# A change to a kernel

A Trainium2 kernel in raw Bass. Each change is traced through the code before it is run; then its result is given, and at the end why.

## The inputs

From the reference program:

~~~python
D_MODEL = 1024
BATCH = 1
SEQ = 256
DEPTH = 1
D_MIX = D_MODEL
D_S5 = D_MIX // 2
S5_GROUP = 16
N_S5_GROUPS = D_S5 // S5_GROUP
S5_STATE = 64
D_GDN = D_MIX - D_S5
GDN_HEAD_DIM = 128
N_GDN_HEADS = D_GDN // GDN_HEAD_DIM
CONV_WIDTH = 4
CHUNK = 64
D_IN = D_S5 + 4 * D_GDN + 2 * N_GDN_HEADS
N_EXPERT_GROUPS = 4
EXPERTS_PER_GROUP = 8
N_EXPERTS = N_EXPERT_GROUPS * EXPERTS_PER_GROUP
TOP_K_IN_GROUP = 2
D_EXPERT = D_MODEL // 4
N_MOD = 6
EPS = 1e-6
DEPTH_2 = 4
N_MIXERS = 3
N_A = (DEPTH_2 + 2) // 3
N_B = (DEPTH_2 + 1) // 3
N_C = DEPTH_2 // 3
D_FF = 2816
NEG_INF = -1e30
HEADS_A = 16
HEAD_DIM_A = D_MODEL // HEADS_A
LEFT_CHUNKS = 8
BAND = (LEFT_CHUNKS + 1) * CHUNK
REL_CLIP = 128
GMLP_CHUNK = 128
D_GATE = D_MODEL
GMLP_GROUPS = 8
GMLP_GROUP_DIM = D_GATE // GMLP_GROUPS
HEADS_C = 8
HEAD_DIM_C = D_MODEL // (2 * HEADS_C)
Q_BLOCK = 128
_drawn_inputs = setup_inputs
def setup_inputs(seed=0):
    out = dict(first_inputs(seed))
    for name, value in second_inputs(seed + 1).items():
        if name != "x":
            out[name + "_2"] = value
    return out
def setup_inputs(seed=0):
    import zlib
    import numpy as np
    out = dict(_drawn_inputs(seed))
    spreads = {}
    factors = {'norm1_g': 3.311,
     'lam_re': 64.0,
     's5_b_re': 4.045,
     's5_b_im': 2.887,
     's5_c_re': 3.217,
     's5_c_im': 3.653,
     'b_glu': 41.285,
     'gdn_norm_g': 3.7,
     'b_ln_g_2': 3.595,
     'b_ln_b_2': 3.162,
     'c_lambda_2': 2.888,
     'norm2_g': 5.974}
    for name, (base, spread) in spreads.items():
        noise = np.random.default_rng([zlib.crc32(name.encode()), seed]).standard_normal(out[name].shape)
        drawn = base * np.exp(spread * noise) if base else spread * noise
        out[name] = jnp.asarray(drawn.astype(out[name].dtype))
    for name, factor in factors.items():
        out[name] = (out[name] * factor).astype(out[name].dtype)
    return out
~~~

## The kernel

This version passes the check below. Parts that the changes do not touch are left out, as marked.

~~~python
import math
from contextlib import ExitStack
import numpy as np
import concourse.bass as bass
from concourse import mybir
F32 = mybir.dt.float32
F32R = mybir.dt.float32r
I32 = mybir.dt.int32
ALU = mybir.AluOpType
ACT = mybir.ActivationFunctionType
AX = mybir.AxisListType.X
P = 128
D = 1024
T = 256
KD = D // P
# ... lines 16 to 26 left out
CS5 = D_S5 // P
# ... lines 28 to 31 left out
S5_TILES = 16
# ... lines 33 to 35 left out
COLS = {}
def _cols(spec):
    at = 0
# ... lines 39 to 42 left out
NCOLS = _cols([("lam_re", 16), ("lam_im", 16), ("log_step", 16), ("s5_d", CS5), ("b_glu", CS5),
               ("conv_w", 12 * CONV), ("norm1", KD), ("norm2", KD), ("gdn_g", 1),
               ("subln", 1), ("c", KD), ("dt_bias", TH), ("a_log", TH), ("lam_c", 4), ("b_ada", 4 * KD), ("ln_g", KD), ("ln_b", KD),
               ("c_re", S5_TILES * 32), ("c_im", S5_TILES * 32)])
MATS = {name: i for i, name in enumerate(["ident", "upto", "ones", "flip"] + [f"level{k}" for k in range(LEVELS)])}
def constants():
# ... lines 49 to 56 left out
    k1 = np.arange(T)
    dist = np.abs(q[:, None] + P - k1).astype(np.float32)
    barred = k1 >= ((q[:, None] + P) // 64 + 1) * 64
    alibi = np.where(barred, np.float32(-1e30), -slopes[:, None, None] * dist)
    alibi = np.repeat(alibi, 2, 0).transpose(1, 0, 2)
    shift = [8 * ((g + 1 + d) % N_GROUPS) for d in range(N_GROUPS) for g in range(N_GROUPS)]
# ... lines 63 to 69 stand in the diff
    def __init__(self):
        self.base = {}
        self.order = {}
        self.at = [0, 0, 0]
    def add(self, name, *counts):
        self.base[name] = tuple(self.at)
        self.at = [a + n for a, n in zip(self.at, counts)]
    def add_order(self, name, slots):
        self.order[name] = tuple(slots)
        self.add(name, *(self.order[name].count(s) for s in range(3)))
# ... lines 80 to 83 left out
PLAN.add_order("w_in", (0, 1) * 5)
PLAN.add("w_glu", 0, 0, 1)
# ... lines 86 to 162 left out
def build(nc, a, out):
    ctx = ExitStack()
    sems = {}
    def S(name):
        if name not in sems:
            sems[name] = ctx.enter_context(nc.semaphore(name))
        return sems[name]
    def sb(name, shape, dt=F32):
        return ctx.enter_context(nc.sbuf_tensor(name, shape, dt))
    with ctx:
# ... lines 173 to 184 left out
        act_f = sb("act_f", [P, KD, T])
# ... lines 186 to 191 left out
        gain_row = sb("gain_row", [P, D])[:]
# ... lines 193 to 201 left out
        small = sb("small", [P, 640])
        half = sb("half", [P, 8])
# ... lines 204 to 206 left out
        arena = sb("arena", [P, 16384])
# ... lines 208 to 218 left out
        psum = ctx.enter_context(nc.psum_tensor("psum", [P, 8, 512], F32))
# ... lines 220 to 223 left out
        def col(name, k=0, n=1):
            at = COLS[name][0] + k
            return cols[:, at:at + n]
# ... lines 227 to 236 left out
        def load(sp, s, n, src):
# ... lines 238 to 240 left out
            sp.dma_start(raw[s][:, :k * src.shape[2]].rearrange("p (k n) -> p k n", k=k), src).then_inc(raw_loaded[s], 16)
# ... lines 242 to 246 left out
        def split_lo(dve, s, n):
            dve.wait_ge(hi_ready[s], n + 1)
            dve.tensor_tensor(wlo[s][:], raw[s][:], whi[s][:].bitcast(F32), ALU.subtract).then_inc(lo_ready[s], 1)
# ... lines 250 to 258 left out
        def slab_free(eng, s):
# ... lines 260 to 266 left out
            else:
                l = int(name[-1])
                eng.wait_ge(S("mix_used"), mix_uses(l, j + n_mix(l) * (name[:2] == "wo")))
                return
            eng.wait_ge(S(("half_used", "pass_gu", "pass_down")[part]), last)
# ... lines 272 to 279 left out
        def slab_lo(dve, name, j):
# ... lines 281 to 285 left out
            dve.tensor_tensor(lo, loaded, hi.bitcast(F32), ALU.subtract).then_inc(S("slab_lo"), 1)
# ... lines 287 to 296 left out
        def proj_t(pe, views, bank, act0=None, act_k=KD, m0=0):
# ... lines 298 to 328 left out
        TILES = tuple(range(NT))
# ... lines 330 to 354 left out
        def power(pool, out_ap, ins, sem):
            ins.then_inc(S("pool_step"), 1)
            pool_steps[0] += 1
            pool.wait_ge(S("pool_step"), pool_steps[0])
            pool.tensor_tensor(out_ap, out_ap, half[:, 0:out_ap.shape[1]], ALU.pow).then_inc(sem, 1)
        def rstd(pool, out_ap, in_ap, scale, eps, sem):
            power(pool, out_ap, pool.tensor_scalar(out_ap, in_ap, scale, eps, ALU.mult, ALU.add), sem)
        def rstd_of_halves(pool, out_ap, means, eps, sem):
            power(pool, out_ap, pool.tensor_scalar(out_ap, means[:, 0:1], means[:, 1:2], eps, ALU.add, ALU.add), sem)
        def pre_pool(pool, n, tiles=TILES):
            for t in tiles:
                pool.wait_ge(S("pre_sums"), 2 * NT * n + 2 * t + 2)
                if n:
                    pool.wait_ge(S("normed"), 2 * NT * (n - 1) + 2 * t + 2)
                rstd_of_halves(pool, r_pre[:, t:t + 1], ss_pre[:, 2 * t:2 * t + 2], EPS, S("pre_rstd"))
        PIECES = ((0, 0, 4, 4), (0, 4, 4, 5), (1, 0, 2, 6), (1, 2, 2, 7), (1, 4, 2, 0), (1, 6, 2, 1))
        N_PIECES = len(PIECES)
        def gain_load(pool, n):
            if n > 2:
                pool.wait_ge(S("normed"), 2 * NT * n)
            pool.dma_start(gain_row, a["gains"][n - 2:n - 1, :].to_broadcast([P, D])).then_inc(S("gain_loaded"), 16)
# ... lines 376 to 414 left out
        def pre_rows_dve(dve, n, tiles=TILES):
            for t in tiles:
                dve.wait_ge(S("pre_rstd"), NT * n + t + 1)
                for h in range(2):
                    hs = slice(h * HALF, (h + 1) * HALF)
                    if n == 0:
                        ins = dve.tensor_scalar(normed_rows(n, t)[:, hs], x[:, t, hs], r_pre[:, t:t + 1], None, ALU.mult)
                    elif n == 1:
                        rows_k = x[:, t, :].rearrange("p (d k) -> p k d", k=KD)[:, 4 * h:4 * h + 4, :]
                        ins = dve.tensor_scalar(th_view(normed_rows(n, t)[:, hs]), rows_k, r_pre[:, t:t + 1], None, ALU.mult)
                    else:
                        dve.wait_ge(S("gain_loaded"), 16 * (n - 1))
                        ins = dve.scalar_tensor_tensor(normed_rows(n, t)[:, hs], x[:, t, hs], r_pre[:, t:t + 1], gain_row[:, hs],
# ... lines 428 to 434 left out
        def pre_mod_act(act, n, n_act, n_f, scales, shifts):
            def modulated(q):
                act.wait_ge(S("transposed"), N_PIECES * n + q + 1)
                t, k0, nk, bank = PIECES[q]
# ... lines 439 to 473 left out
        def steps(eng, name):
            count = [0]
            def done(ins):
                ins.then_inc(S(name), 1)
                count[0] += 1
                eng.wait_ge(S(name), count[0])
            return done
        def bc(ap, n):
            return ap.unsqueeze(2).to_broadcast([P, ap.shape[1], n])
# ... lines 483 to 486 left out
        def y_wait(eng, n, t, h):
            l, part = divmod(n, 3)
            if part == 1 and t:
                eng.wait_ge(S("mix_used"), mix_uses(l, n_mix(l) + 2 * h + 1))
            elif part == 1:
                eng.wait_ge(S("y_ready"), 2 + 2 * n + h + 1)
            elif h:
                eng.wait_ge(S("pass_down"), pass_no(2 * l + part // 2, LAST1 if t else LAST0) + 1)
            else:
                eng.wait_ge(S("y_ready"), 2 + 2 * n + t + 1)
# ... lines 497 to 539 left out
        def ff_up(pe, f, n, half):
            i, t = FF_PASSES[n]
            g = pass_no(f, n)
            if i == 0:
                pe.wait_ge(S("act_lo"), act_before(turn_act_index(ff_norm(f))) + 2 * t + half + 1)
# ... lines 545 to 554 left out
            last.then_inc(S("pass_gu" if half else "half_used"), 1)
# ... lines 556 to 561 left out
        def ff_down(pe, f, n):
# ... lines 563 to 569 left out
            for m in range(2):
                for j in range(2):
                    js, ms = slice(j * P, (j + 1) * P), slice(m * 512, (m + 1) * 512)
# ... lines 573 to 717 left out
        def next_lo(dve, name, j, n):
            if j + 2 < n:
                split_lo(dve, *slab_at(name, j + 2))
# ... lines 721 to 723 left out
        def cols_used(eng, name, j):
            s, n = slab_at(name, j)
            eng.wait_ge(slab_used[s], n + 1)
# ... lines 727 to 809 left out
            post_gain(dve, n, 1, 1)
        at = [64]
        def tiny(n):
            at[0] += n
            return small[:, at[0] - n:at[0]]
# ... lines 815 to 821 stand in the diff
        wsmall = sb("wsmall", [P, KD, 44])
        w_router, w_ab = wsmall[:, :, 0:36], wsmall[:, :, 36:44]
        N_ADA, ADA_FIRST = 6 * D // 256, 2 * D // 256
        mod = arena[:, 0:6 * D]
        ada_tiles = [raw[0][:], raw[1][:], raw[2][:], act_f[:].rearrange("p k t -> p (k t)"), scratch[:, 2048:4096],
                     arena[:, 0:2048], arena[:, 3072:5120]]
# ... lines 828 to 833 left out
        def ada_load(sp, j):
# ... lines 835 to 837 left out
            elif j >= ADA_FIRST + 3:
# ... lines 839 to 855 left out
        def ada_dve(dve, done, j):
            dve.wait_ge(S("ada_used"), j + 1)
            sem = S("proj_evac" if j < ADA_FIRST else "ada_evac")
            part, c = divmod(j, D // 256)
            if part in (2, 5):
                dve.wait_ge(S("bias_loaded"), 32)
                row = mod[:, j * 256:(j + 1) * 256]
                dve.tensor_tensor(row, row, ada_bank(j), ALU.add).then_inc(sem, 1)
            else:
                if part < 2:
                    dve.tensor_tensor(diag[:], ada_bank(j).rearrange("p (k n) -> p k n", k=2), rep(ident, 2), ALU.mult).then_inc(sem, 1)
                else:
                    r = slice(32 * c, 32 * c + 32)
                    picked = diag[r].rearrange("p t n -> p (t n)").rearrange("p (k i) -> p k i", k=KD)
                    dve.tensor_tensor(picked, ada_bank(j)[r].rearrange("p (i k) -> p k i", k=KD),
                                      ident[r, r].unsqueeze(1).to_broadcast([32, KD, 32]), ALU.mult).then_inc(sem, 1)
                dve.wait_ge(sem, j + 1 if j < ADA_FIRST else j - ADA_FIRST + 1)
                if part < 2:
                    done(dve.reduce_sum(modc[:, part, 2 * c:2 * c + 2], diag[:], AX))
                else:
                    done(dve.reduce_sum(modc[r, part - 1, :], picked, AX))
        def mod_dve(dve, done, shift, norm):
            for q in (shift, shift + 1):
# ... lines 879 to 886 stand in the diff
        C1 = 6.28125
        def s5_param_act(act):
            act.wait_ge(S("cols_loaded"), 16)
            act.activation(c_act, col("c", 0, KD), ACT.Silu).then_inc(S("s5_act"), 1)
            act.activation(step_s, col("log_step", 0, 16), ACT.Exp).then_inc(S("s5_act"), 1)
            act.wait_ge(S("s5_dve"), S5_DVE["s5_lr"][0])
            act.activation(rad_s, lr_s, ACT.Exp).then_inc(S("s5_act"), 1)
            act.wait_ge(S("s5_dve"), S5_DVE["s5_angle"][0])
            act.activation(sin_s, red_s, ACT.Sin).then_inc(S("s5_act"), 1)
            act.activation(cos_s, k_s, ACT.Sin).then_inc(S("s5_act"), 1)
        def s5_param_dve(dve, done):
# ... lines 898 to 900 left out
            dve.memset(half[:], -0.5).then_inc(S("s5_dve"), 1)
            dve.wait_ge(S("s5_act"), S5_ACT["s5_step"][0])
            dve.tensor_tensor(lr_s, col("lam_re", 0, 16), step_s, ALU.mult).then_inc(S("s5_dve"), 1)
            done(dve.tensor_tensor(th_s, col("lam_im", 0, 16), step_s, ALU.mult))
            done(dve.tensor_scalar(k_s, th_s, 1 / TWO_PI, 12582912.0, ALU.mult, ALU.add))
            done(dve.tensor_scalar(k_s, k_s, 12582912.0, None, ALU.subtract))
            done(dve.scalar_tensor_tensor(red_s, k_s, -C1, th_s, ALU.mult, ALU.add))
            done(dve.scalar_tensor_tensor(red_s, k_s, -(TWO_PI - C1), red_s, ALU.mult, ALU.add))
            done(dve.tensor_scalar(red_s, red_s, 3.1415925, -3.1415925, ALU.min, ALU.max))
            done(dve.tensor_scalar(k_s, red_s, -1.0, None, ALU.mult))
            done(dve.tensor_tensor(k_s, k_s, red_s, ALU.max))
            dve.tensor_scalar(k_s, k_s, -1.0, math.pi / 2, ALU.mult, ALU.add).then_inc(S("s5_dve"), 1)
# ... lines 913 to 918 stand in the diff
            done(dve.tensor_tensor(den_s, lre, lre, ALU.mult))
            done(dve.tensor_tensor(tmp_s, lim, lim, ALU.mult))
            done(dve.tensor_tensor(den_s, den_s, tmp_s, ALU.add))
            done(dve.reciprocal(den_s, den_s))
            done(dve.tensor_tensor(tmp_s, ca_s, lre, ALU.mult))
            done(dve.tensor_tensor(k_s, cb_s, lim, ALU.mult))
            done(dve.tensor_tensor(k_s, k_s, tmp_s, ALU.add))
            done(dve.tensor_tensor(tmp_s, cb_s, lre, ALU.mult))
# ... lines 927 to 971 stand in the diff
        k_t = area(4, 1024).rearrange("p (c t) -> p c t", c=HEADS)
        v_t = scratch[:, 1024:2048].rearrange("p (c t) -> p c t", c=HEADS)
        qkv = [q_t, k_t, v_t]
        PADT = T + CONV - 1
        pads = [scratch[:, 2048 + s * 2 * PADT:2048 + (s + 1) * 2 * PADT].rearrange("p (m t) -> p m t", m=2) for s in range(2)]
        ab_bank = psum[:, 7, 0:16].rearrange("p (t e) -> p t e", t=NT)
        def w_in_pe(pe):
            cols_pe(pe, "w_in", 0, 10, ADA_FIRST, 0)
            pe.wait_ge(S("narrow_loaded"), 32)
            for t in range(NT):
                for k in range(KD):
                    last = pe.matmul(ab_bank[:, t, :], act_f[:, k, t * P:(t + 1) * P], w_ab[:, k, :], start=k == 0, stop=k == KD - 1)
            last.then_inc(S("gates_raw"), 1)
        def w_in_act(act):
            for j in range(10):
                s = j % 2
                cols_used(act, "w_in", j)
                bank = psum[:, 4 + s, :].rearrange("p (m t) -> p m t", m=2)
                if j < 2:
                    act.activation(u[:, 2 * j:2 * j + 2, :], bank, ACT.Copy).then_inc(S("proj_evac"), 1)
                elif j < 8:
# ... lines 993 to 995 left out
                    act.activation(pads[s][:, :, CONV - 1:], bank, ACT.Copy).then_inc(S("proj_evac"), 1)
                else:
                    act.activation(zs[:, 2 * (j - 8):2 * (j - 8) + 2, :], bank, ACT.Silu).then_inc(S("proj_evac"), 1)
                next_hi(act, "w_in", j, 10)
            split_hi(act, GD, PLAN.base["w_glu"][GD])
        def w_in_dve(dve, done):
            for s in range(2):
# ... lines 1003 to 1008 stand in the diff
                    dst = qkv[jj // 2][:, 2 * (jj % 2):2 * (jj % 2) + 2, :]
                    for i in range(CONV):
                        for m in range(2):
                            w = col("conv_w", (2 * jj + m) * CONV + i)
                            src = pads[j % 2][:, m, i:i + T]
                            if i == 0:
                                last = dve.tensor_scalar(dst[:, m, :], src, w, None, ALU.mult)
                            else:
                                last = dve.scalar_tensor_tensor(dst[:, m, :], src, w, dst[:, m, :], ALU.mult, ALU.add)
# ... lines 1018 to 1053 stand in the diff
                    last = pe.matmul(y, cx_nim[:, j, :], q4[:, m, :], start=False, stop=True)
                last.then_inc(S("s5_y"), 1)
            ada_pe(pe, ADA_FIRST + 8)
            pe.wait_ge(S("glu_lo"), 2)
            pe.wait_ge(lo_ready[GD], PLAN.base["w_glu"][GD] + 1)
            for m in range(2):
                last = proj_t(pe, slab_views(GD, 4), m, act_k=CS5, m0=2 * m)
# ... lines 1061 to 1095 stand in the diff
                dve.tensor_tensor(act_lo[:, 2 * q:2 * q + 2, :], act_f[:, 2 * q:2 * q + 2, :],
                                  act_hi[:, 2 * q:2 * q + 2, :].bitcast(F32), ALU.subtract).then_inc(S("glu_lo"), 1)
            sg = arena[:, 14336:15360].rearrange("p (m t) -> p m t", m=CS5)
            for m in range(CS5):
                dve.wait_ge(S("glu_gate"), m + 1)
                dve.tensor_tensor(act_f[:, m, :], act_f[:, m, :], sg[:, m, :], ALU.mult).then_inc(S("act_f"), 1)
            ada_dve(dve, done, ADA_FIRST + 9)
        def s5_act(act):
            for q in range(2):
                act.wait_ge(S("s5_yd"), 2 * q + 2)
                act.activation(act_f[:, 2 * q:2 * q + 2, :], act_f[:, 2 * q:2 * q + 2, :], ACT.Gelu_apprx_tanh).then_inc(S("glu_f"), 1)
                act.wait_ge(S("glu_f"), q + 1)
                act.activation(act_hi[:, 2 * q:2 * q + 2, :], act_f[:, 2 * q:2 * q + 2, :], ACT.Copy).then_inc(S("glu_hi"), 1)
            sg = arena[:, 14336:15360].rearrange("p (m t) -> p m t", m=CS5)
            act.wait_ge(slab_used[GD], PLAN.base["w_glu"][GD] + 1)
            for m in range(CS5):
                act.activation(sg[:, m, :], psum[:, m // 2, (m % 2) * T:(m % 2 + 1) * T], ACT.Sigmoid, bias=col("b_glu", m))\
                   .then_inc(S("glu_gate"), 1)
        def column_sums(pe, out_ap, sq_ap, sem):
# ... lines 1115 to 1117 left out
            last.then_inc(sem, 1)
        def diagonals(dve, out_ap, cols_ap, sem):
            n = cols_ap.shape[1] // 2
            for i in range(2):
                dve.tensor_tensor(th_view(out_ap[:, i * n * P:(i + 1) * n * P]), rep(ident, n), bc(cols_ap[:, i * n:(i + 1) * n], P),
                                  ALU.mult).then_inc(sem, 1)
        def rows_of(pe, bank, diag_ap, diag_sem, before, sem):
# ... lines 1125 to 1129 left out
            last.then_inc(sem, 1)
# ... lines 1131 to 1152 left out
        def gdn_pe(pe):
            upto = mat("upto")
            pe.wait_ge(S("qk_sq"), 2)
            pe.wait_ge(S("glu_gate"), CS5)
# ... lines 1157 to 1189 left out
            m3, mt3, n3, p3 = (th_view(b) for b in (m_inv, mt_inv, n_t, p_sb))
            for lv in range(LEVELS):
                for hf in range(2):
                    es = range(4 * hf, 4 * hf + 4)
                    if lv:
                        pe.wait_ge(S("inv_done"), 2 * (lv - 1) + hf + 1)
# ... lines 1196 to 1202 left out
                for hf in range(2):
                    es = range(4 * hf, 4 * hf + 4)
                    pe.wait_ge(S("inv_masked"), 2 * lv + hf + 1)
# ... lines 1206 to 1247 left out
        def gdn_act(act):
# ... lines 1249 to 1257 left out
            act.activation(ea_s, col("a_log", 0, TH), ACT.Exp).then_inc(S("gdn_act"), 1)
# ... lines 1259 to 1284 left out
        def gdn_dve(dve, done):
# ... lines 1286 to 1299 left out
            dve.tensor_copy(th_view(g_b), bc(g_s, P)).then_inc(S("g_rows"), 1)
            dve.tensor_copy(th_view(beta_b), bc(beta_s, P)).then_inc(S("g_rows"), 1)
# ... lines 1302 to 1320 left out
            dve.tensor_tensor(tail_s, last_g, gc_s.rearrange("p (h t) -> p h t", h=HEADS)[:, :, 0], ALU.subtract).then_inc(S("tail"), 1)
# ... lines 1322 to 1340 left out
            dve.tensor_tensor(th_view(vb), th_view(banks(2)), bc(beta_s, P), ALU.mult).then_inc(S("nat_read"), 1)
            ada_dve(dve, done, ADA_FIRST + 15)
            halves = [[ap[:, hf * 512:(hf + 1) * 512] for ap in (m_inv, mt_inv, p_sb)] for hf in range(2)]
            for lv in range(LEVELS):
                for hf in range(2):
                    dve.wait_ge(S("inv_p"), 2 * lv + hf + 1)
                    dve.tensor_tensor(th_view(halves[hf][2]), th_view(psum[:, hf, :]), rep(mat(f"level{lv}"), 4), ALU.mult)\
                       .then_inc(S("inv_masked"), 1)
                for hf in range(2):
                    if lv:
                        dve.wait_ge(S("inv_q"), 2 * lv + hf + 1)
                        m, mt = half_blocks(halves[hf][0], lv, 0), half_blocks(halves[hf][1], lv, 1)
                        dve.tensor_tensor(m, m, half_blocks(psum[:, 2 + hf, :], lv, 0), ALU.subtract)
                        dve.tensor_tensor(mt, mt, half_blocks(psum[:, 4 + hf, :], lv, 1), ALU.subtract).then_inc(S("inv_done"), 1)
# ... lines 1355 to 1368 left out
            for h in range(HEADS):
                dve.scalar_tensor_tensor(act_f[:, CS5 + h, :], tok_view(o_f)[:, h, :], col("gdn_g"), zs[:, h, :], ALU.mult, ALU.mult)\
                   .then_inc(S("act_f"), 1)
# ... lines 1372 to 1377 left out
        gmax, gden, wmax, m1, m2, pair_e, w1, w2 = (tiny(NT) for _ in range(8))
# ... lines 1379 to 1405 left out
        def first_places(eng, r):
            for w in ((0,), (1,), (2,), (0, 2), (1,), (0, 1))[r]:
                eng.wait_ge(slab_used[w], PLAN.base["end"][w])
        def router_pe(pe):
            for t in range(NT):
                for k in range(KD):
                    for q, (pt, k0, nk, _) in enumerate(PIECES):
                        if (pt, k0) == (t, k):
                            pe.wait_ge(S("act_f"), 8 * 2 + sum(p[2] for p in PIECES[:q + 1]) // 2)
# ... lines 1415 to 1420 left out
        def gather_pe(pe, q):
            b = BLOCK_ORDER[q]
            pe.wait_ge(S("moe_mask"), q + 1)
            for half in range(2):
                if q >= 2:
                    pe.wait_ge(S("moe_block_f"), 2 * (q - 2) + half + 1)
# ... lines 1427 to 1466 left out
        def down_pe(pe, n):
# ... lines 1468 to 1479 left out
            for m in range(2):
                for j in range(2):
                    js, ms = slice(j * P, (j + 1) * P), slice(m * 512, (m + 1) * 512)
# ... lines 1483 to 1589 left out
        def router_dve(dve, done):
# ... lines 1591 to 1627 left out
            for b in BLOCK_ORDER:
                d, at0 = min(b, 3), P * (b == 4)
# ... lines 1630 to 1707 left out
        SC = T + P
# ... lines 1709 to 1747 left out
        def qkv_act(act, l, j0, j1):
            name = f"mix{l}"
            for j in range(j0, j1):
# ... lines 1751 to 1754 left out
                bank = psum[:, 4 + (j if j < 4 else j % 2), :].rearrange("p (m t) -> p m t", m=2)
                if j < 4:
                    act.activation(v_a[:, :, j * 256:(j + 1) * 256], bank, ACT.Copy).then_inc(S("proj_evac"), 1)
                elif j < 8:
                    act.activation(q_a[:, 2 * j - 8:2 * j - 6, :], bank, ACT.Copy, scale=0.125).then_inc(S("proj_evac"), 1)
                else:
                    act.activation(k_a[:, 2 * j - 16:2 * j - 14, :], bank, ACT.Copy).then_inc(S("proj_evac"), 1)
# ... lines 1762 to 1798 left out
        def att_pe(pe, l):
            n = ATT.index(l)
            turn = mat("ident") if KINDS[l] == 2 else mat("flip")
            def scores(g):
# ... lines 1803 to 1811 left out
                for hh in range(2):
                    h = 2 * g + hh
                    rs, c, bank = slice((h % 2) * 64, (h % 2 + 1) * 64), h // 2, 2 * (g % 2) + hh
# ... lines 1815 to 1829 left out
            def out_of(g):
                pe.wait_ge(S("pt"), TURNS * n + g + 1)
                if g >= 2:
                    if KINDS[l] == 0:
                        pe.wait_ge(S("act_f"), 8 * f_index(l) + g - 1)
                    else:
                        pe.wait_ge(S("att_read"), TURNS * same_before(l) + g - 1)
                for hh in range(2):
                    p0, p1 = pt_a[:, hh * SC:hh * SC + T], pt_a[:, hh * SC + T:(hh + 1) * SC]
                    if KINDS[l] == 0:
                        h = 2 * g + hh
                        dst, vs = psum[hh * 64:(hh + 1) * 64, 6 + g % 2, 0:T], slice(h * 64, (h + 1) * 64)
                    else:
                        dst, vs = psum[:, 6 + g % 2, 0:T], slice(g * P, (g + 1) * P)
# ... lines 1844 to 1866 left out
        def att_act(act, l):
# ... lines 1868 to 1878 left out
            def read_out(g):
                act.wait_ge(S("att_o"), TURNS * n + g + 1)
                o = psum[:, 6 + g % 2, 0:T]
                if KINDS[l] == 0:
                    act.activation(act_f[:, g, :], o, ACT.Copy).then_inc(S("act_f"), 1)
# ... lines 1884 to 1904 left out
        def att_dve(dve, l, done):
# ... lines 1906 to 1913 left out
            def normalise(g):
# ... lines 1915 to 1921 left out
                dve.tensor_tensor(pr[:, :, 0:T], pr[:, :, 0:T], bc(inv[:, 0:2], T), ALU.mult).then_inc(S("prob"), 1)
                dve.tensor_tensor(pr[:, :, T:SC], pr[:, :, T:SC], bc(inv[:, 2:4], P), ALU.mult).then_inc(S("prob"), 1)
# ... lines 1924 to 1931 left out
            if KINDS[l] == 2:
# ... lines 1933 to 1936 left out
                for h in range(8):
                    dve.scalar_tensor_tensor(act_f[:, h, :], act_f[:, h, :], subg, psum[:, h // 2, (h % 2) * T:(h % 2 + 1) * T], ALU.mult, ALU.mult)\
                       .then_inc(S("act_f"), 1)
# ... lines 1940 to 1945 left out
        def gmlp_loads(pool, l):
            pool.wait_ge(S("act_lo"), act_before(act_index(l - 1, 2)) + 4)
            pool.dma_start(ws_in, a["b_w_s"].rearrange("g t s -> t g s")).then_inc(S("ws_in"), 16)
            pool.dma_start(bs_b, a["b_b_s"].to_broadcast([P, D])).then_inc(S("b_rows"), 16)
# ... lines 1950 to 1968 left out
        def gmlp_act(act, l):
            name = f"mix{l}"
            for j in range(8):
                act.wait_ge(S("mix_used"), mix_uses(l, j))
                bank = psum[:, 4 + (j if j < 4 else j % 2), :].rearrange("p (m t) -> p m t", m=2)
# ... lines 1974 to 1977 left out
                else:
                    act.activation(u_b[:, 2 * j - 8:2 * j - 6, :], bank, ACT.Gelu).then_inc(S("proj_evac"), 1)
# ... lines 1980 to 1993 left out
        def gmlp_dve(dve, l, done):
# ... lines 1995 to 2022 left out
            for i in range(4):
# ... lines 2024 to 2027 left out
                dve.tensor_tensor(act_f[:, pair, :], act_f[:, pair, :], u_b[:, pair, :], ALU.mult).then_inc(S("act_f"), 2)
        def row_load(pool, r):
# ... lines 2030 to 2033 left out
            pool.dma_start(rows[:, r % 2, :], a["rows"][r:r + 1, :].to_broadcast([P, D])).then_inc(S(f"row_loaded{r % 2}"), 16)
        @block.sync
        def _(sp):
# ... lines 2037 to 2070 left out
            for s, (name, j) in enumerate(STREAM):
# ... lines 2072 to 2081 left out
                for h, half_src in enumerate(halves):
# ... lines 2083 to 2088 left out
        @block.gpsimd
        def _(pool):
            done = steps(pool, "pool_order")
            pool.dma_start(wsmall[:, :, 0:36], a["w_router"].rearrange("(p k) n -> p k n", p=P)).then_inc(S("narrow_loaded"), 16)
            pool.dma_start(wsmall[:, :, 36:44], a["w_in"][:, 2560:2568].rearrange("(k p) n -> p k n", p=P)).then_inc(S("narrow_loaded"), 16)
# ... lines 2094 to 2099 stand in the diff
            row_load(pool, 0)
            row_load(pool, 1)
            gain_load(pool, 2)
            final_pool(pool)
            pre_pool(pool, 2)
# ... lines 2105 to 2123 left out
        def _(act):
# ... lines 2125 to 2127 left out
            for part in (2, 5):
                gate = slice(part * D, (part + 1) * D)
                act.dma_start(mod[:, gate], a["b_ada"][:, gate].to_broadcast([P, D])).then_inc(S("bias_loaded"), 16)
# ... lines 2131 to 2158 left out
            post_act(act, 3 * LAYERS - 1, 1)
        @block.vector
        def _(dve):
            done = steps(dve, "dve_order")
            dve.wait_ge(S("cols_loaded"), 16)
            s5_param_dve(dve, done)
# ... lines 2165 to 2170 stand in the diff
            pre_dve(dve)
            head_dve(dve, "w_in", 1)
            w_in_dve(dve, done)
            s5_dve(dve, done)
            gdn_dve(dve, done)
            split_dve(dve, 1)
# ... lines 2177 to 2236 left out
def kernel(**inputs):
# ... lines 2238 to 2260 left out
    parts = {
# ... lines 2262 to 2301 left out
~~~

## The check

Each version is built for the chip and then run in the instruction-level simulator with its race detector on. The run must end, and the outputs must be finite and agree with the reference within bounds. A version can fail by a data race, a semaphore race, a deadlock, NaN or inf, wrong values, a read of memory that it has not written, or a refusal by the build. The simulator fills memory that was never written with NaN and refuses most reads of bytes that still belong to an earlier tile.

## Change 1, to the kernel above

~~~diff
--- before.py
+++ after.py
@@ -63,7 +63,10 @@
     first = np.tile(np.concatenate([np.array([8, 7, 6, 5, 4, 3, 2, 1]), 0.1 * np.array([4, 3, 2, 1]), shift]).astype(np.float32), (P, 1))
     return mats, np.ascontiguousarray(alibi.astype(np.float32)), first
 S5_ACT = {"c_act": (1,), "s5_step": (2,), "s5_rad": (3,), "s5_turn": (4, 5)}
-S5_DVE = {"half": (1,), "s5_lr": (2,), "s5_angle": (3,), "s5_coef": (4,)}
+S5_DVE = {"half": (1,), "s5_lr": (2,), "s5_angle": (3,), "turn_pow": (4, 5, 6, 7, 8, 9, 10), "s5_c": (11,), "table_im": (12, 13),
+          "s5_last": (14, 15, 16, 17)}
+TABLE_SHARED = 5
+S5_POOL = {"table": (2, 4, 6, 8, 10, 11, 12), "carry": (13, 14, 15, 16)}
 GDN_ACT = {"gate_exp": (1, 2, 3), "gate_ln": (4,), "eg": (5,), "egc": (6,), "tail_exp": (7,), "decay_exp": (8,), "kc_read": (9,), "vn_read": (10, 12), "state_read": (11,), "gdn_sq": (13,), "gdn_of": (14,)}
 GDN_PE = {"g_cum": (1,), "g_cum_rows": (2,), "beta_rows": (3,), "kk_qk": (4, 5), "k_nat": (6,), "v_nat": (7,), "kc": (8,), "v_new": (9, 11), "state": (10,), "gdn_o": (12,)}
 class Plan:
@@ -815,7 +818,7 @@
         eps_col, one_col, warm = tiny(1), tiny(1), tiny(1)
         c_act = tiny(KD)
         step_s, lr_s, rad_s, th_s, k_s, red_s, sin_s, cos_s, den_s, ca_s, cb_s, tmp_s = (tiny(16) for _ in range(12))
-        turn_w = small[:, at[0]:at[0] + 32]
+        pw = gain_row[:, 0:384]
         g_s, beta_s, sp_s, e_s, gc_s, egc_s, bg_s, ea_s = (tiny(TH) for _ in range(8))
         tail_s = tiny(HEADS)
         f_sum, f_rstd = tiny(NT), tiny(NT)
@@ -879,8 +882,11 @@
                 done(dve.tensor_tensor(modc[:, q, :], modc[:, q, :], col("b_ada", q * KD, KD), ALU.add))
             dve.scalar_tensor_tensor(modc[:, shift + 1, :], modc[:, shift + 1, :], 1.0, col(norm, 0, KD), ALU.add, ALU.mult)\
                .then_inc(S("mod_cols"), 1)
-        e_re = arena[:, 6 * 1024:10 * 1024].rearrange("p (j t) -> p j t", j=S5_TILES)
-        e_im = arena[:, 10 * 1024:14 * 1024].rearrange("p (j t) -> p j t", j=S5_TILES)
+        e_re = arena[:, 6 * 1024:8 * 1024].rearrange("p (j t) -> p j t", j=S5_TILES)
+        e_im = arena[:, 8 * 1024:10 * 1024].rearrange("p (j t) -> p j t", j=S5_TILES)
+        def turn_pow(lv):
+            return (cos_s, sin_s) if lv == 0 else (pw[:, 32 * lv:32 * lv + 16], pw[:, 32 * lv + 16:32 * lv + 32])
+        step_re, step_im, last_re, last_im, carry_re, carry_im, pw_a, pw_b = (pw[:, 256 + 16 * i:272 + 16 * i] for i in range(8))
         cx_re = col("c_re", 0, 512).rearrange("p (j h) -> p j h", j=S5_TILES)
         cx_nim = col("c_im", 0, 512).rearrange("p (j h) -> p j h", j=S5_TILES)
         TWO_PI = 2 * math.pi
@@ -913,6 +919,15 @@
             dve.wait_ge(S("s5_act"), S5_ACT["s5_turn"][1])
             dve.wait_ge(S("s5_act"), S5_ACT["s5_rad"][0])
             lre, lim = col("lam_re", 0, 16), col("lam_im", 0, 16)
+            for lv in range(1, 8):
+                (a_re, a_im), (b_re, b_im) = turn_pow(lv - 1), turn_pow(lv)
+                dve.tensor_tensor(pw_a, a_re, a_re, ALU.mult)
+                dve.tensor_tensor(pw_b, a_im, a_im, ALU.mult)
+                done(dve.scalar_tensor_tensor(b_im, a_re, 2.0, a_im, ALU.mult, ALU.mult))
+                dve.tensor_tensor(b_re, pw_a, pw_b, ALU.subtract).then_inc(S("s5_dve"), 1)
+                dve.wait_ge(S("s5_dve"), S5_DVE["turn_pow"][lv - 1])
+            dve.tensor_tensor(step_re, rad_s, turn_pow(7)[0], ALU.mult)
+            dve.tensor_tensor(step_im, rad_s, turn_pow(7)[1], ALU.mult)
             done(dve.tensor_tensor(ca_s, rad_s, cos_s, ALU.mult))
             done(dve.tensor_scalar(ca_s, ca_s, 1.0, None, ALU.subtract))
             done(dve.tensor_tensor(cb_s, rad_s, sin_s, ALU.mult))
@@ -927,45 +942,52 @@
             done(dve.tensor_tensor(cb_s, ca_s, lim, ALU.mult))
             done(dve.tensor_tensor(cb_s, tmp_s, cb_s, ALU.subtract))
             done(dve.tensor_tensor(cb_s, cb_s, den_s, ALU.mult))
-            dve.tensor_tensor(ca_s, k_s, den_s, ALU.mult).then_inc(S("s5_dve"), 1)
+            done(dve.tensor_tensor(ca_s, k_s, den_s, ALU.mult))
+        def table_part(eng, done, lv, im, at0, sem):
+            d = 1 << lv
+            m1, m2 = (arena[:, at0 + 1024 * i:at0 + 1024 * i + 16 * d].rearrange("p (j t) -> p j t", j=16) for i in range(2))
+            w_re, w_im = turn_pow(lv)
+            src, dst = slice(0, d), slice(d, 2 * d)
+            eng.tensor_tensor(m1, e_re[:, :, src], bc(w_im if im else w_re, d), ALU.mult)
+            done(eng.tensor_tensor(m2, e_im[:, :, src], bc(w_re if im else w_im, d), ALU.mult))
+            eng.tensor_tensor((e_im if im else e_re)[:, :, dst], m1, m2, ALU.add if im else ALU.subtract).then_inc(sem, 1)
         def s5_tables_pool(pool, done):
             pool.wait_ge(S("s5_act"), S5_ACT["s5_turn"][1])
-            wr, wi = turn_w[:, 0:16], turn_w[:, 16:32]
-            w2, w3 = lr_s, th_s
             pool.memset(e_re[:, :, 0:1], 1.0)
-            pool.memset(e_im[:, :, 0:1], 0.0)
-            pool.tensor_copy(wr, cos_s)
-            done(pool.tensor_copy(wi, sin_s))
-            for d in (1, 2, 4, 8, 16, 32, 64, 128):
-                if d == 32:
-                    pre_pool(pool, 0)
-                for at0 in range(0, d, 64):
-                    n = min(d, 64)
-                    m1 = arena[:, 14336:14336 + 16 * n].rearrange("p (j t) -> p j t", j=16)
-                    m2 = arena[:, 15360:15360 + 16 * n].rearrange("p (j t) -> p j t", j=16)
-                    src, dst = slice(at0, at0 + n), slice(d + at0, d + at0 + n)
-                    pool.tensor_tensor(m1, e_re[:, :, src], bc(wr, n), ALU.mult)
-                    done(pool.tensor_tensor(m2, e_im[:, :, src], bc(wi, n), ALU.mult))
-                    done(pool.tensor_tensor(e_re[:, :, dst], m1, m2, ALU.subtract))
-                    pool.tensor_tensor(m1, e_re[:, :, src], bc(wi, n), ALU.mult)
-                    done(pool.tensor_tensor(m2, e_im[:, :, src], bc(wr, n), ALU.mult))
-                    done(pool.tensor_tensor(e_im[:, :, dst], m1, m2, ALU.add))
-                pool.tensor_tensor(w2, wr, wr, ALU.mult)
-                done(pool.tensor_tensor(w3, wi, wi, ALU.mult))
-                done(pool.tensor_tensor(w2, w2, w3, ALU.subtract))
-                done(pool.tensor_tensor(w3, wr, wi, ALU.mult))
-                pool.tensor_tensor(wi, w3, w3, ALU.add)
-                done(pool.tensor_copy(wr, w2))
-            pool.wait_ge(S("s5_dve"), S5_DVE["s5_coef"][0])
-            m1 = arena[:, 14336:14336 + 512].rearrange("p (j t) -> p j t", j=16)
-            m2 = arena[:, 14848:14848 + 512].rearrange("p (j t) -> p j t", j=16)
-            pool.tensor_tensor(m1, cx_re, bc(cb_s, 32), ALU.mult)
-            done(pool.tensor_tensor(m2, cx_nim, bc(cb_s, 32), ALU.mult))
-            done(pool.tensor_tensor(cx_re, cx_re, bc(ca_s, 32), ALU.mult))
-            done(pool.tensor_tensor(cx_re, cx_re, m2, ALU.subtract))
-            done(pool.tensor_tensor(cx_nim, cx_nim, bc(ca_s, 32), ALU.mult))
-            done(pool.tensor_tensor(cx_nim, cx_nim, m1, ALU.add))
-            pool.tensor_scalar(cx_nim, cx_nim, -1.0, None, ALU.mult).then_inc(S("s5_tables"), 1)
+            done(pool.memset(e_im[:, :, 0:1], 0.0))
+            for lv in range(7):
+                if lv:
+                    pool.wait_ge(S("s5_dve"), S5_DVE["turn_pow"][lv - 1])
+                    pool.wait_ge(S("s5_pool"), S5_POOL["table"][lv - 1])
+                    if lv > TABLE_SHARED:
+                        pool.wait_ge(S("s5_dve"), S5_DVE["table_im"][lv - TABLE_SHARED - 1])
+                table_part(pool, done, lv, 0, 14336, S("s5_pool"))
+                if lv < TABLE_SHARED:
+                    pool.wait_ge(S("s5_pool"), 2 * lv + 1)
+                    table_part(pool, done, lv, 1, 14336, S("s5_pool"))
+            pre_pool(pool, 0)
+        def s5_table_dve(dve, done, lv):
+            dve.wait_ge(S("s5_pool"), S5_POOL["table"][lv - 1])
+            table_part(dve, done, lv, 1, 10240, S("s5_dve"))
+            dve.wait_ge(S("s5_dve"), S5_DVE["table_im"][lv - TABLE_SHARED])
+        def s5_c_dve(dve, done):
+            m1, m2 = (arena[:, 12288 + 512 * i:12800 + 512 * i].rearrange("p (j t) -> p j t", j=16) for i in range(2))
+            dve.tensor_tensor(m1, cx_re, bc(cb_s, 32), ALU.mult)
+            done(dve.tensor_tensor(m2, cx_nim, bc(cb_s, 32), ALU.mult))
+            dve.tensor_tensor(cx_re, cx_re, bc(ca_s, 32), ALU.mult)
+            done(dve.tensor_tensor(cx_nim, cx_nim, bc(ca_s, 32), ALU.mult))
+            dve.tensor_tensor(cx_re, cx_re, m2, ALU.subtract)
+            dve.scalar_tensor_tensor(cx_nim, cx_nim, -1.0, m1, ALU.mult, ALU.subtract).then_inc(S("s5_dve"), 1)
+        def s5_carry_pool(pool, done):
+            for gg in range(CS5):
+                js = slice(4 * gg, 4 * gg + 4)
+                pool.wait_ge(S("s5_dve"), S5_DVE["s5_last"][gg])
+                pool.tensor_tensor(carry_re[:, js], last_re[:, js], step_re[:, js], ALU.mult)
+                pool.tensor_tensor(pw_a[:, js], last_im[:, js], step_im[:, js], ALU.mult)
+                pool.tensor_tensor(carry_im[:, js], last_re[:, js], step_im[:, js], ALU.mult)
+                done(pool.tensor_tensor(pw_b[:, js], last_im[:, js], step_re[:, js], ALU.mult))
+                pool.tensor_tensor(carry_re[:, js], carry_re[:, js], pw_a[:, js], ALU.subtract)
+                pool.tensor_tensor(carry_im[:, js], carry_im[:, js], pw_b[:, js], ALU.add).then_inc(S("s5_pool"), 1)
         u = area(0, 1024).rearrange("p (c t) -> p c t", c=CS5)
         zs = area(1, 1024).rearrange("p (c t) -> p c t", c=HEADS)
         q_t = area(3, 1024).rearrange("p (c t) -> p c t", c=HEADS)
@@ -1003,6 +1025,7 @@
                 last = dve.memset(pads[s][:, :, 0:CONV - 1], 0.0)
             last.then_inc(S("pads_zero"), 1)
             for j in range(10):
+                next_lo(dve, "w_in", j, 10)
                 if 2 <= j < 8:
                     jj = j - 2
                     dve.wait_ge(S("proj_evac"), ADA_FIRST + j + 1)
@@ -1018,36 +1041,39 @@
                         if i < CONV - 1:
                             done(last)
                     last.then_inc(S("convolved"), 1)
-                next_lo(dve, "w_in", j, 10)
             split_lo(dve, GD, PLAN.base["w_glu"][GD])
-        parts = [[b[:, i * 512:(i + 1) * 512].rearrange("p (m t) -> p m t", m=2) for i in range(4)]
+        parts = [[b[:, i * 512:(i + 1) * 512].rearrange("p (m t) -> p m t", m=4) for i in range(4)]
                  for b in (arena[:, 14336:16384], scratch[:, 2048:4096])]
+        S5_GROUPS = [(c, gg) for c in range(2) for gg in range(CS5)]
+        def s5_in(g, im):
+            at = (g % 2) * T + im * P
+            return psum[:, 0:4, at:at + P]
+        def s5_y(gg):
+            return psum[:, 4 + gg % 2, (gg // 2) * T:(gg // 2 + 1) * T]
         def s5_pe(pe):
             b_re, b_im = (junk[:, i * 512:(i + 1) * 512].rearrange("p (c s) -> p c s", c=CS5) for i in range(2))
             pe.wait_ge(S("s5_b_loaded"), 16)
             def bu(g):
                 if g >= 2:
                     pe.wait_ge(S("s5_turned"), g - 1)
-                for m in range(2):
-                    j = 2 * g + m
-                    r, c = 32 * (j % 4), j // 4
-                    bank = psum[:, 2 * (g % 2) + m, :]
-                    pe.matmul(bank[:, 0:T], b_re[r:r + 32, c, :], u[r:r + 32, c, :], start=True, stop=True)
-                    last = pe.matmul(bank[:, T:2 * T], b_im[r:r + 32, c, :], u[r:r + 32, c, :], start=True, stop=True)
+                c, gg = S5_GROUPS[g]
+                for m in range(4):
+                    r = slice(32 * m, 32 * m + 32)
+                    for i, b in enumerate((b_re, b_im)):
+                        last = pe.matmul(s5_in(g, i)[:, m, :], b[r, gg, :], u[r, gg, c * P:(c + 1) * P], start=True, stop=True)
                 last.then_inc(S("s5_bu"), 1)
             pe.wait_ge(S("proj_evac"), ADA_FIRST + 10)
-            pe.wait_ge(S("s5_tables"), 1)
             bu(0)
-            for g in range(8):
+            pe.wait_ge(S("s5_dve"), S5_DVE["s5_c"][0])
+            for g, (c, gg) in enumerate(S5_GROUPS):
                 if g < 7:
                     bu(g + 1)
                 ada_pe(pe, ADA_FIRST + g)
                 pe.wait_ge(S("s5_states"), g + 1)
                 q1, q4, q2, q3 = parts[g % 2]
-                for m in range(2):
-                    j = 2 * g + m
-                    r, c = 32 * (j % 4), j // 4
-                    y = psum[r:r + 32, 4 + c % 2, (c // 2) * T:(c // 2 + 1) * T]
+                for m in range(4):
+                    j, r = 4 * gg + m, slice(32 * m, 32 * m + 32)
+                    y = s5_y(gg)[r, c * P:(c + 1) * P]
                     pe.matmul(y, cx_re[:, j, :], q1[:, m, :], start=True, stop=False)
                     pe.matmul(y, cx_re[:, j, :], q2[:, m, :], start=False, stop=False)
                     pe.matmul(y, cx_nim[:, j, :], q3[:, m, :], start=False, stop=False)
@@ -1061,35 +1087,46 @@
             last.then_inc(slab_used[GD], 1)
             ada_pe(pe, ADA_FIRST + 9)
         def s5_dve(dve, done):
-            for g in range(8):
+            def through(gg):
+                dve.wait_ge(S("s5_y"), CS5 + gg + 1)
+                dve.scalar_tensor_tensor(act_f[:, gg, :], u[:, gg, :], col("s5_d", gg), s5_y(gg), ALU.mult, ALU.add).then_inc(S("s5_yd"), 1)
+            dve.wait_ge(S("s5_pool"), S5_POOL["table"][6])
+            for g, (c, gg) in enumerate(S5_GROUPS):
                 p1, p2, p3, p4 = parts[g % 2]
                 dve.wait_ge(S("s5_bu"), g + 1)
                 if g >= 2:
                     dve.wait_ge(S("s5_y"), g - 1)
-                b = psum[:, 2 * (g % 2):2 * (g % 2) + 2, :]
-                er, ei = e_re[:, 2 * g:2 * g + 2, :], e_im[:, 2 * g:2 * g + 2, :]
-                dve.tensor_tensor(p1, b[:, :, 0:T], er, ALU.mult)
-                dve.tensor_tensor(p2, b[:, :, T:2 * T], ei, ALU.mult)
-                dve.tensor_tensor(p3, b[:, :, T:2 * T], er, ALU.mult)
-                ins = dve.tensor_tensor(p4, b[:, :, 0:T], ei, ALU.mult)
+                bu_re, bu_im = s5_in(g, 0), s5_in(g, 1)
+                js = slice(4 * gg, 4 * gg + 4)
+                er, ei = e_re[:, js, :], e_im[:, js, :]
+                dve.tensor_tensor(p1, bu_re, er, ALU.mult)
+                dve.tensor_tensor(p2, bu_im, ei, ALU.mult)
+                dve.tensor_tensor(p3, bu_im, er, ALU.mult)
+                ins = dve.tensor_tensor(p4, bu_re, ei, ALU.mult)
                 ins.then_inc(S("s5_turned"), 1)
                 dve.wait_ge(S("s5_turned"), g + 1)
                 dve.tensor_tensor(p1, p1, p2, ALU.add)
                 done(dve.tensor_tensor(p3, p3, p4, ALU.subtract))
-                for m in range(2):
-                    r = rad_s[:, 2 * g + m:2 * g + m + 1].to_broadcast([P, T])
+                if c:
+                    dve.wait_ge(S("s5_pool"), S5_POOL["carry"][gg])
+                    dve.tensor_tensor(p1[:, :, 0], p1[:, :, 0], carry_re[:, js], ALU.add)
+                    done(dve.tensor_tensor(p3[:, :, 0], p3[:, :, 0], carry_im[:, js], ALU.add))
+                for m in range(4):
+                    r = rad_s[:, 4 * gg + m:4 * gg + m + 1].to_broadcast([P, P])
                     dve.tensor_tensor_scan(p2[:, m, :], r, p1[:, m, :], 0.0, ALU.mult, ALU.add)
                     last = dve.tensor_tensor_scan(p4[:, m, :], r, p3[:, m, :], 0.0, ALU.mult, ALU.add)
                 done(last)
+                if c == 0:
+                    dve.tensor_copy(last_re[:, js], p2[:, :, P - 1])
+                    dve.tensor_copy(last_im[:, js], p4[:, :, P - 1]).then_inc(S("s5_dve"), 1)
                 dve.tensor_tensor(p1, p2, er, ALU.mult)
                 dve.scalar_tensor_tensor(p3, p4, -1.0, ei, ALU.mult, ALU.mult)
                 dve.tensor_tensor(p4, p4, er, ALU.mult)
                 dve.tensor_tensor(p2, p2, ei, ALU.mult).then_inc(S("s5_states"), 1)
                 ada_dve(dve, done, ADA_FIRST + g)
-            dve.wait_ge(S("s5_y"), 8)
-            for c in range(CS5):
-                y = psum[:, 4 + c % 2, (c // 2) * T:(c // 2 + 1) * T]
-                dve.scalar_tensor_tensor(act_f[:, c, :], u[:, c, :], col("s5_d", c), y, ALU.mult, ALU.add).then_inc(S("s5_yd"), 1)
+                if c and gg:
+                    through(gg - 1)
+            through(CS5 - 1)
             ada_dve(dve, done, ADA_FIRST + 8)
             for q in range(2):
                 dve.wait_ge(S("glu_hi"), q + 1)
@@ -2094,6 +2131,7 @@
             pool.dma_start(first[:], a["first"]).then_inc(S("first_loaded"), 16)
             pool.wait_ge(S("s5_dve"), S5_DVE["half"][0])
             s5_tables_pool(pool, done)
+            s5_carry_pool(pool, done)
             pre_pool(pool, 1)
             pool.wait_ge(S("x_ready"), NT)
             pool.dma_start(slot_no, a["slot_no"]).then_inc(S("slot_no_loaded"), 16)
@@ -2165,6 +2203,10 @@
             dve.wait_ge(S("mats_loaded"), 16)
             for j in range(ADA_FIRST):
                 ada_dve(dve, done, j)
+                if j == 0:
+                    s5_c_dve(dve, done)
+                elif j in (2, 4):
+                    s5_table_dve(dve, done, TABLE_SHARED + j // 2 - 1)
             pre_rows_dve(dve, 0)
             mod_dve(dve, done, 0, "norm1")
             head_dve(dve, "w_in", 0)
~~~

### Trace

**1. Hunks in order.**
- Constants: new counts for `s5_dve` (1 to 17) and `s5_pool` (1 to 16), `TABLE_SHARED = 5`.
- `turn_w` is replaced by `pw = gain_row[:, 0:384]`.
- `e_re` is arena 6144:8192 and `e_im` 8192:10240, each [P,16,128]. Levels 1..7 of `turn_pow`, `step_*`, `last_*`, `carry_*`, `pw_a` and `pw_b` lie in `pw`.
- `s5_param_dve` gains a squaring loop and `step_*`.
- The last line of `s5_param_dve` no longer increments `s5_dve`. `table_part`, `s5_table_dve`, `s5_c_dve` and `s5_carry_pool` are added, `s5_tables_pool` is rewritten, and `s5_tables` is gone.
- `next_lo` moves to the head of the `w_in_dve` loop.
- `parts` becomes m=4. `s5_in` covers banks 0:4, `s5_y` banks 4 and 5, and `s5_pe` is regrouped.
- `s5_dve` runs two chunks with a carry and `through`.
- Pool calls `s5_carry_pool`. DVE calls `s5_c_dve` and `s5_table_dve` in the ada loop.

**2. Counts of `s5_dve`.** half 1, lr 2, angle 3, squaring lv=1..7 gives 4..10, `s5_c_dve` (j=0) 11, table lv=5 (j=2) 12, lv=6 (j=4) 13, `last_im` copies 14..17. All increments come from DVE and match the constants.

**3. Counts of `s5_pool`.** lv 0..4 increment twice (2,4,6,8,10), lv 5 gives 11, lv 6 gives 12, carry gives 13..16. DVE lv=5 waits for table[4]=10, and lv=6 for table[5]=11. Pool lv=6 waits for `table_im[0]`=12, which needs only pool count 10. No cycle forms there.

**4. `pw` layout.** Levels 1..7 take 32:256 and the eight vectors take 256:384. Is `gain_load(pool, 2)` a hazard? It comes on Pool after `pre_pool(pool, 1)` and `x_ready`, which follow the S5 stage. `s5_carry_pool` reads `step_*` after `s5_dve` ≥ 14, later than the `done` calls behind their writes.

**5. Squaring loop.** `pw_a`, `pw_b` and `b_im` are written, `done` waits on the third, and `b_re` is waited on before the next trip overwrites `pw_a`. That b = a² gives w^128 at lv=7. The chain is closed by these waits.

**6. Tables.** The largest m1/m2 hold 16·64 = 1024 elements, at 14336:16384 on Pool and 10240:12288 on DVE. `s5_c_dve` uses 12288:13312. All are disjoint from `mod` (0:6144). Pool lv=5 writes `e_re[32:64]` while DVE reads 0:32 and writes `e_im[32:64]`, so the bytes are disjoint. In `s5_c_dve`, −(nim·ca) − m1 equals the old −(nim·ca + m1). `cb_s` and `ca_s` are both behind `done`.

**7. Carry.** The turned state is z_t = e^{-iθt}x_t. The true state at 127 of chunk 0 is e^{iθ127}z_127, and the next step adds r·e^{iθ128}z_127. That is `step·last`, added at t=0 with scan seed 0. The arithmetic holds. The copies read `p2[..,127]` and `p4[..,127]`, and a few instructions later `p4` and `p2` are overwritten in place. This is a write after read on DVE's in-order queue. The same pattern stands between `p1 = p2·er` and `p2 = p2·ei` in the unchanged lines. It stays a minor doubt.

**8. Moved `next_lo`.** At j it waits for `hi_ready` of slab j+2. ACT makes that after evacuating j, and evacuating j needs at most the convolution of j−2 (lines 993 to 995 are left out). That convolution precedes it on DVE, so no deadlock follows. ACT's `cols_used` on slab j comes before that hi, which orders the `wlo` overwrite.

**9. PSUM banks of `s5_in`.** `at = (g % 2) * T + im * P` and `psum[:, 0:4, at:at + P]`. Even g uses columns 0:256 and odd g columns 256:512 of all four banks 0..3, on all 128 partitions. The old code gave even g banks 0,1 and odd g banks 2,3.
- PE: `bu(0)` increments `s5_bu` to 1. After `s5_dve` ≥ 11, met long before, comes `bu(1)`. Its guard `if g >= 2` is false, so it has no wait and writes banks 0..3, columns 256:512.
- DVE at g=0: `wait_ge(s5_bu, 1)`, then four reads of banks 0..3, columns 0:256.
- Does anything order these reads against `bu(1)`? DVE waits only for count 1 of `s5_bu`, and PE waits for nothing from DVE that covers these reads.
- Middle trip: `bu(3)` waits for `s5_turned` ≥ 2, the reads of g=1. It is issued at PE trip g=2 after `s5_states` ≥ 2, just as DVE begins reading g=2 from the same banks.
- Last trip: `bu(7)` meets the reads of g=6 in the same way.

The Trainium skill, "PSUM — Partial Sum Buffer", states that a TensorE write and a VectorE read on one bank × quadrant collide even at disjoint columns, and that guarding must be by bank. The write and the read are unordered in the same bank and quadrant, so this is a bank conflict.

**10. Row tiles in `bu`.** Row tile m writes bank m alone, for both re and im. Each matmul has `start=True, stop=True`, so clearing the written-bits harms nothing. This part is sound.

**11. y accumulation.** Each m uses quadrant m and columns c·128 within `s5_y(gg)`. The four matmuls run back to back with `start` on the first. A later start clears bits and not data, so chunk 0 survives.

**12. `through`.** `through(gg)` waits for `s5_y` ≥ 5+gg, which is group g=4+gg. At DVE g=5, after `s5_states` = 6, `through(0)` reads bank 4 while PE writes gg=1 into bank 5. PE's next write, gg=2 into bank 4, needs `s5_states` ≥ 7, incremented later in DVE order than the read. `through(1)` on bank 5 precedes `s5_states` = 8 likewise. `through(2)` reads bank 4 while gg=3 writes bank 5, and `through(3)` waits for 8. The banks alternate correctly.

**13. Removed waits.** `s5_tables` ≥ 1 on PE is replaced by `s5_dve` ≥ 11 for `cx_*`. DVE's table reads now wait on `s5_pool` ≥ 12, which also frees 14336:16384 for `parts[0]`. The final `s5_y` ≥ 8 is kept inside `through(3)`.

**14. Forecast.** Counts, addresses and arithmetic hold, and no build refusal appears in the printed lines. The fault of step 9 is structural: `bu(1)` writes banks 0..3 with no order against DVE's reads of group 0 in those banks, and each later group repeats it. The Trainium skill does not say how the race detector treats disjoint columns, but the check counts a bank conflict as a data race. The expected first failure is that conflict.

Verdict before the run: it fails with a data race (chance of passing: 25 in 100).

### Result

The version failed with a data race.

~~~text
PsumBankConflict: PSUM bank conflict (core 0): DVE READ(psum) and the earlier PE WRITE(psum) both use PSUM bank 0, partitions 0-31, and nothing orders them: the earlier instruction is PE instruction #586 and engine DVE is only synchronized with PE instructions through #584.
Prior Instruction I-9714 :  PE Matmult out=[dt.float32@psum_set+384:[[4096, 128], [1, 128]]] in=[dt.float32@arena_set+256:[[16384, 32], [1, 128]], dt.float32@scratch_set+640:[[4096, 32], [1, 128]]] start_tensor_calc=True stop_tensor_calc=True tile_size=(32, 128) tile_position=(0, 0) 
Current Instruction I-5936 : DVE TensorTensor wait:S[s5_bu]>=1 out=[dt.float32@arena_set+14336:[[16384, 128], [1, 512]]] in=[dt.float32@psum_set:[[4096, 128], [512, 4], [1, 128]], dt.float32@arena_set+6144:[[16384, 128], [1, 512]]] op=AluOpType.mult 
~~~

## Trying a fix

Step 9 found it: PE #586, a `bu(1)` matmul at column 384 (byte 1536) of bank 0, is unordered with DVE's first group-0 read, synchronized through #584. Every `bu(g)` needs the reads of g-1 finished; waiting keeps one bank per row tile, as step 10 needs.

~~~diff
--- before.py
+++ after.py
@@ -1055,6 +1055,6 @@
             pe.wait_ge(S("s5_b_loaded"), 16)
             def bu(g):
-                if g >= 2:
-                    pe.wait_ge(S("s5_turned"), g - 1)
+                if g:
+                    pe.wait_ge(S("s5_turned"), g)
                 c, gg = S5_GROUPS[g]
                 for m in range(4):
~~~

With `s5_turned` at g, all four reads of group g-1 have finished before `bu(g)` writes banks 0 to 3, and DVE reads group g only after `s5_bu` reaches g+1. No cycle forms: `s5_turned` = g needs only `bu(g-1)` and, from the third group, `s5_y` of an earlier PE trip. A later fault may have been hidden, in the early `through` writes to `act_f` or in the left-out uses of `gain_row`, which leaves moderate risk. Chance of passing: 83 in 100.

The patched version failed with a data race.

~~~text
RaceCondition: Single-core race (core 0)
WRITE(arena) without proper synchronization with prior op READ(arena) which is DVE instruction #177, but this WRITE is only synchronized with DVE instructions through #175.
Prior Instruction I-5954 : DVE TensorCopy out=[dt.float32@gain_row_set+304:[[1024, 128], [1, 4]]] in=[dt.float32@arena_set+15999:[[16384, 128], [128, 4]]]  update:S[s5_dve]++1
Current Instruction I-5957 : DVE TensorTensor out=[dt.float32@arena_set+15872:[[16384, 128], [1, 512]]] in=[dt.float32@arena_set+15872:[[16384, 128], [1, 512]], dt.float32@arena_set+6144:[[16384, 128], [1, 512]]] op=AluOpType.mult 
~~~

### A second try, on top of the first

The bank conflict is gone; a race that it hid now shows. In group 0, `p4` is arena 15872:16384. The `last_im` copy, DVE #177, reads column 127 of its four rows from 15999, and `dve.tensor_tensor(p4, p4, er, ALU.mult)` then overwrites all 512 elements. The last wait, `done(last)` after the scans, covers DVE only through #175. The two copies added by the change come after it, and queue order alone is not accepted for this write after read, which step 7 kept as a minor doubt. `last_re` has the same slip with the later overwrite of `p2`. A repair can supply a DVE wait between both copies and the overwrites. The `last_im` copy already raises `s5_dve` to `S5_DVE["s5_last"][gg]`, so waiting for that count covers both and shifts no count.

~~~diff
--- before.py
+++ after.py
@@ -1120,4 +1120,5 @@
                     dve.tensor_copy(last_re[:, js], p2[:, :, P - 1])
                     dve.tensor_copy(last_im[:, js], p4[:, :, P - 1]).then_inc(S("s5_dve"), 1)
+                    dve.wait_ge(S("s5_dve"), S5_DVE["s5_last"][gg])
                 dve.tensor_tensor(p1, p2, er, ALU.mult)
                 dve.scalar_tensor_tensor(p3, p4, -1.0, ei, ALU.mult, ALU.mult)
~~~

Groups 0 to 3 raise `s5_dve` to 14 to 17, and each wait names the count its own copy has just made, so it cannot deadlock. Both copies finish before `p4` and `p2` are overwritten. The carry additions at column 0 already end in `done`. What remains is the second chunk, `through`, and left-out users of `gain_row`, none of which the run has reached; the printed lines order them. Chance of passing: 80 in 100.

The patched version passed the check.

The pass confirms both causes at their places; the patched version was not run on a chip. The first patch cures the bank conflict. The second removes the race that the check reports; nothing printed shows that a chip would meet it, since DVE's queue is in order and two further DVE instructions stand between the `last_im` copy and the overwrite of `p4`, so there the wait may only satisfy the check. The first patch gives up the overlap of `bu(g+1)` with DVE's reads of group g, and the copy wait could stand just before the `p4` overwrite.

"needs only `bu(g-1)`" is false: `ada_used` and the carry counts are waited for too. "the printed lines order them" was a guess for left-out `gain_row` users.

## Why change 1 failed

The Trainium skill, "PSUM — Partial Sum Buffer", gives the rule: two engines on one bank × quadrant collide even at disjoint columns. The original kernel was protected by `2 * (g % 2) + m`, which kept the parities in separate banks, so `s5_turned` ≥ g − 1 was enough.

The second fault is one of order within DVE: the check did not accept the overwrite of `p4` without a wait that covers the earlier `last_im` copy, which reads `p4` in another pattern. The unchanged `p1 = p2·er` followed by `p2 = p2·ei` passes without one; there both instructions read the whole of `p2` in the same pattern and the second overwrites it in place, while the copies take one column in 128.

On a chip, that page gives a `PSUM_COLLISION` error and wrong reads where the accesses overlap in time (not run).

The trace in hindsight. Step 9 decided the first failure, naming the unguarded `bu(1)` against DVE's reads of group 0, the pair in the first message.

Step 7 held the second failure as a minor doubt and set it aside by comparison with `p1 = p2·er` and `p2 = p2·ei`. The second run settles that doubt for the `last_im` copy: the check refuses it without a wait. The `last_re` copy stands in the same order before the overwrite of `p2`, but no run reported it by itself.

Step 4 took the order of `x_ready` after the S5 stage from left-out lines, and step 8 rested on left-out waits in `w_in_act` and `split_hi`.

The first message settles step 14's doubt: the detector objects by bank and partition range, at disjoint columns too. Step 10 bears on the choice of repair, since the patched version keeps its one bank per row tile. Step 12's early `through` reads stand unchanged in the patched version, which passed.

To carry over. When a change re-lays a double-buffered PSUM region, work out the bank and quadrant of each buffer, not only its columns. If TensorE fills one buffer while VectorE reads the other with no wait between them, the two must not share a bank × quadrant. When it also adds a read of a buffer that is later overwritten in another pattern, look for a wait that covers that read: this check can ask for one on the same engine too.
